# A change to a kernel

A Trainium2 kernel in raw Bass. Each change is traced through the code before it is run; then its result is given, and at the end why.

## The inputs

From the reference program:

~~~python
D_MODEL = 1024
BATCH = 1
SEQ = 512
DEPTH = 1
CHUNK = 64
LEFT_CHUNKS = 8
BAND = LEFT_CHUNKS + 1
EPS = 1e-5
D_FF = 2816
SSD_HEADS = 16
SSD_HEAD_DIM = 64
SSD_INNER = SSD_HEADS * SSD_HEAD_DIM
SSD_GROUPS = 2
SSD_STATE = 128
CONV_WIDTH = 4
CONV_DIM = SSD_INNER + 2 * SSD_GROUPS * SSD_STATE
ATT_HEADS = 8
ATT_HEAD_DIM = 64
ATT_INNER = ATT_HEADS * ATT_HEAD_DIM
MAX_REL = 256
MIX_WIDTH = SSD_INNER + ATT_INNER
PROJ_DIM = SSD_INNER + CONV_DIM + SSD_HEADS + 3 * ATT_INNER
DEPTH_2 = 2
PLE_DIM = 256
N_A_LAYERS = DEPTH_2 // 2
N_B_LAYERS = DEPTH_2 - N_A_LAYERS
GDN_HEADS = 8
GDN_HEAD_DIM = 128
GDN_WIDTH = GDN_HEADS * GDN_HEAD_DIM
GDN_CHUNK = 64
SB_HEADS = 8
SB_HEAD_DIM = 128
SB_WIDTH = SB_HEADS * SB_HEAD_DIM
SB_BLOCK = 128
FFN_HIDDEN = -(-8 * D_MODEL // (3 * 256)) * 256
EPS_2 = 1e-6
_drawn_inputs = setup_inputs
def setup_inputs(seed=0):
    out = dict(first_inputs(seed))
    for name, value in second_inputs(seed + 1).items():
        if name != "x":
            out[name + "_2"] = value
    return out
def setup_inputs(seed=0):
    import zlib
    import numpy as np
    out = dict(_drawn_inputs(seed))
    spreads = {}
    factors = {'ffn1_norm': 3.893,
     'ssd_norm': 3.308,
     'rel_bias': 8.0,
     'ffn2_norm': 6.852,
     'ln_mix_2': 3.123,
     'ln_ffn_2': 3.433,
     'ln_ple_2': 8.0,
     'gdn_norm_2': 5.903,
     'kv_norm_2': 5.655,
     'k_norm_2': 8.0,
     'sb_q_norm_2': 8.0}
    for name, (base, spread) in spreads.items():
        noise = np.random.default_rng([zlib.crc32(name.encode()), seed]).standard_normal(out[name].shape)
        drawn = base * np.exp(spread * noise) if base else spread * noise
        out[name] = __import__('jax').numpy.asarray(drawn.astype(out[name].dtype))
    for name, factor in factors.items():
        out[name] = (out[name] * factor).astype(out[name].dtype)
    return out
~~~

## The kernel

This version passes the check below. Parts that the changes do not touch are left out, as marked.

~~~python
from contextlib import ExitStack, contextmanager
import numpy as np
import concourse.bass as bass
from concourse import mybir
F32, F32R = mybir.dt.float32, mybir.dt.float32r
ALU, ACT, AX = mybir.AluOpType, mybir.ActivationFunctionType, mybir.AxisListType
P = 128
T = 512
NB = T // P
# ... lines 10 to 16 stand in the diff
REL = 256
GDN_HEADS = 8
EPS_1, EPS_2 = 1e-5, 1e-6
UNIT = 8 * P
W_SLOTS, RAW_SLOTS = 4, 2
# ... lines 22 to 25 left out
    plan, at = {}, 0
# ... lines 27 to 34 left out
COL, N_COL = column_plan()
LEVELS = (1, 2, 4, 8, 16, 32, 64)
MASKS = ["ident", "ones", "upper", "strict", "neg_tri", "neg_ones"] + [f"merge{b}" for b in LEVELS]
def constant_tiles():
    s, r = np.meshgrid(np.arange(P), np.arange(P), indexing="ij")
    tiles = [s == r, s >= 0, r >= s, r > s, -(s >= r).astype(np.float32), -np.ones((P, P))]
# ... lines 41 to 43 left out
class Walk:
    def __init__(self):
        self.unit = 0
        self.bank = 0
# ... lines 48 to 50 left out
        self.tiles = 0
        self.sums = 0
        self.norms = 0
        self.mids = 0
        self.gated = 0
        self.hups = 0
# ... lines 57 to 62 stand in the diff
        self.unit += count
        self.bank += count
        self.group ^= 1
        return at
    def square_layer(self, units):
        at = (self.unit, self.bank, self.group, self.prev_bank, self.squares)
# ... lines 69 to 74 left out
def each(eng, count, body, first=0, begin=0):
    at, end = begin + first, begin + count
    for u in range(begin, at):
        body(0, u)
    laps = (end - at) // 4
    if laps >= 2:
        with eng.Fori(0, laps) as i:
            for j in range(at, at + 4):
                body(i, j)
        at += laps * 4
    for u in range(at, end):
        body(0, u)
def tile_at(t, u):
    if isinstance(u, int):
        return t[:, u, :]
    return t[:, bass.ds(u, 1), :].rearrange("p a t -> p (a t)")
def col_at(t, u, n=1):
    return t[:, u:u + n] if isinstance(u, int) else t[:, bass.ds(u, n)]
FFN_UNITS = sum(2 * n + 2 * (n // 2) for n in HALVES)
AT_MIXER1 = FFN_UNITS
AT_MIXER2 = 2 * FFN_UNITS + 33 + 12
GATE_UNIT, OUT_UNIT = 25, 33
# ... lines 97 to 102 stand in the diff
    def place_of(item):
        return GATE_UNIT + item[1] if item[0] == "gate" else OUT_UNIT + 4 * item[1] + item[2]
    mixer2 = [24] + list(range(24)) + [place_of(item) for pair in FILLS + (TAIL2,) for item in pair]
# ... lines 106 to 112 left out
    order = list(range(count))
# ... lines 114 to 119 left out
        self.eng, self.sem, self.n, self.turn = eng, sem, 0, 0
# ... lines 121 to 136 left out
def build(nc, units, x_t, p_t, vectors, constants, rel_table, out_t):
    base = (nc.sbuf_base + 31) // 32 * 32
    limit = nc.sbuf_usable_end
    KB = 1024
    def place(name, at, shape, dtype=F32):
        size = int(np.prod(shape[1:])) * 4
        assert base + at + size <= limit, (name, base + at + size, limit)
        return nc.alloc_sbuf_tensor_at(name, shape, dtype, offset=base + at)
    with ExitStack() as ctx:
        def sem(name):
            return ctx.enter_context(nc.semaphore(name))
        raw = place("raw", 0, [P, RAW_SLOTS, UNIT])
        w_hi = place("w_hi", 8 * KB, [P, W_SLOTS, UNIT], F32R)
        w_lo = place("w_lo", 24 * KB, [P, W_SLOTS, UNIT], F32R)
        h = place("h", 40 * KB, [P, DK, T])
        x_hi = place("x_hi", 56 * KB, [P, DK, T], F32R)
        x_lo = place("x_lo", 72 * KB, [P, DK, T], F32R)
        mid_hi = place("mid_hi", 88 * KB, [P, 12, T], F32R)
        mid_lo = place("mid_lo", 112 * KB, [P, 12, T], F32R)
        rstd = place("rstd", 136 * KB, [P, T])
        sum_sq = place("sum_sq", 138 * KB, [P, T])
        sq = place("sq", 140 * KB, [P, 2, T])
        vec = place("vec", 144 * KB, [P, N_COL])
        assert N_COL <= 320
        const = place("const", 144 * KB + 1280, [P, len(MASKS), P])
        sel = place("sel", 144 * KB + 1280 + len(MASKS) * P * 4, [P, 40], F32R)
        XG, MID_HI, MID_LO = 56 * KB, 88 * KB, 112 * KB
        M = 152 * KB
        mask = {name: const[:, i, :] for i, name in enumerate(MASKS)}
# ... lines 166 to 172 stand in the diff
        r_fin = place("r_fin", MID_HI + 46 * KB, [P, T])
        qk = place("qk", M, [P, 8, T])
        v_tok = place("v_tok", M + 16 * KB, [P, NB, T])
        toep = place("toep", M + 24 * KB, [P, ATT_HEADS, T])
        bc = place("bc", M + 40 * KB, [P, 4, T])
        cs_row = place("cs_row", M + 48 * KB, [SSD_HEADS, T])
# ... lines 179 to 233 left out
        ps = ctx.enter_context(nc.psum_tensor("ps", [P, 8, T], F32))
# ... lines 235 to 237 left out
        s_w = [sem(f"unit_loaded_{i}") for i in range(RAW_SLOTS)]
        s_whi = sem("w_hi_ready")
        s_wlo = sem("w_lo_ready")
        s_used = sem("units_used")
        s_bank = sem("square_result_ready")
        s_free = sem("banks_free")
# ... lines 244 to 246 left out
        s_xlo = sem("x_lo_ready")
# ... lines 248 to 250 left out
        s_act1 = sem("gate_activated")
        s_prod = sem("gated_ready")
        s_mhi = sem("mid_hi_ready")
        s_mlo = sem("mid_lo_ready")
        s_dve = sem("vector_steps")
        s_act = sem("scalar_steps")
        s_hup = sem("h_updated")
        s_p = sem("p_loaded")
# ... lines 259 to 273 stand in the diff
            if w.norms == 0:
                pe.wait_ge(s_const2, 16)
            pe.wait_ge(s_sum, 8 * (w.norms + 1))
            nc.tensor.matmul(ps[:, bank, :], ones, sum_sq[:, :], start=True, stop=True).then_inc(s_msum, 1)
        def pe_column_layer(pe, w, count, after_first=None, x_hi=x_hi, x_lo=x_lo, sum_after=0):
            n0, b0, g = w.column_layer(count)
            def body(i, j):
                u, slot = i * 4 + j, (n0 + j) % W_SLOTS
                pe.wait_ge(s_wlo, n0 + u + 1)
                pe.wait_ge(s_free, b0 + u + 1)
                for k in range(DK):
                    if j == 0:
                        pe.wait_ge(s_xlo, w.tiles - DK + k + 1)
                    hi, lo = w_hi[:, slot, k * P:(k + 1) * P], w_lo[:, slot, k * P:(k + 1) * P]
                    out = ps[:, 4 * g + j % 4, :]
                    nc.tensor.matmul(out, hi, x_hi[:, k, :], start=(k == 0), stop=False)
                    nc.tensor.matmul(out, hi, x_lo[:, k, :], start=False, stop=False)
                    last = nc.tensor.matmul(out, lo, x_hi[:, k, :], start=False, stop=(k == DK - 1))
                last.then_inc(s_used, 1)
                if j == sum_after and after_first is not None:
                    after_first(4 * (g ^ 1))
            each(pe, count, body, first=sum_after + 1)
        def pe_square_half(pe, w, tiles, rhs, ready):
            n0, b0, g, prev, _ = w.square_layer(tiles // 2)
            for kp in range(tiles // 2):
                slot = (n0 + kp) % W_SLOTS
                pe.wait_ge(s_wlo, n0 + kp + 1)
                if kp == 0:
                    pe.wait_ge(s_free, prev + 4)
                for k2 in range(2):
                    k = 2 * kp + k2
                    ready(k)
                    r_hi, r_lo = rhs(k)
                    for m in range(4):
                        at = k2 * T + m * P
                        hi, lo = w_hi[:, slot, at:at + P], w_lo[:, slot, at:at + P]
                        out = ps[:, 4 * g + m, :]
                        nc.tensor.matmul(out, hi, r_hi, start=(k == 0), stop=False)
                        nc.tensor.matmul(out, hi, r_lo, start=False, stop=False)
                        last = nc.tensor.matmul(out, lo, r_hi, start=False, stop=(k == tiles - 1))
                        if k == tiles - 1 and m < 3:
                            last.then_inc(s_bank, 1)
                last.then_inc(s_used, 1)
        def wait_square(eng, layer, units_, m):
# ... lines 318 to 320 left out
            else:
                eng.wait_ge(s_used, n0 + units_)
        def act_round(act, i, n):
# ... lines 324 to 330 stand in the diff
            c = COL[gain][0] if gain else None
# ... lines 332 to 338 stand in the diff
                if squares:
                    if w.sums >= 2:
# ... lines 341 to 343 left out
                if gain == "final_mix":
# ... lines 345 to 347 left out
                    nc.scalar.activation(sq2[:, m % 2, :], h[:, m, :], ACT.Square, scale=vec[:, f:f + 1]).then_inc(s_sq2, 1)
        def dve_prep(dve, w, tiles, gain, squares=True, x_hi=x_hi, x_lo=x_lo):
            for m in tiles:
                if gain:
                    c = COL[gain][0] + m
                    dve.wait_ge(s_xhi, w.tiles + 1)
                    nc.vector.scalar_tensor_tensor(out=x_lo[:, m, :], in0=h[:, m, :], scalar=vec[:, c:c + 1],
                                                   in1=x_hi[:, m, :].bitcast(F32), op0=ALU.mult, op1=ALU.subtract).then_inc(s_xlo, 1)
                    w.tiles += 1
                if squares:
# ... lines 358 to 360 left out
                    else:
                        dve.wait_ge(s_sum, w.sums)
                        nc.vector.tensor_tensor(sum_sq[:, :], sum_sq[:, :], sq[:, m % 2, :], ALU.add).then_inc(s_sum, 1)
                    w.sums += 1
                if gain == "final_mix":
# ... lines 366 to 368 left out
                    else:
                        dve.wait_ge(s_sum2, m)
                        nc.vector.tensor_tensor(sum2[:, :], sum2[:, :], sq2[:, m % 2, :], ALU.add).then_inc(s_sum2, 1)
        def act_rstd(act, w, bank, eps):
            act.wait_ge(s_msum, w.norms + 1)
            nc.scalar.activation(rstd[:, :], ps[:, bank, :], ACT.Ln, bias=eps, scale=1.0 / D).then_inc(s_lnv, 1)
# ... lines 375 to 457 stand in the diff
                wait_square(dve, layer, units_, m)
                t = 4 * side + m
                nc.vector.scalar_tensor_tensor(out=h[:, t, :], in0=ps[:, 4 * layer[2] + m, :], scalar=scale, in1=h[:, t, :],
                                               op0=ALU.mult, op1=ALU.add).then_inc(s_free, 1)
                if prep and m:
                    dve_prep(dve, w, [t - 1], gain)
            if prep:
                dve_prep(dve, w, [4 * side + 3], gain)
# ... lines 466 to 489 left out
        s_col = sem("columns_ready")
        s_totp = sem("totals_in_psum")
# ... lines 492 to 498 stand in the diff
        s_dmin = sem("diagonal_exponents_ready")
        s_m = sem("decayed_cb_ready")
# ... lines 501 to 516 left out
        PAIR = {p_: n_ for n_, p_ in enumerate(pairs())}
# ... lines 518 to 520 left out
        def score_bank(ib):
            bank, at = ((1, 3 * P), (2, 0), (1, 0), (0, 0))[ib]
# ... lines 523 to 525 left out
        def pe_mixer1(pe, w):
            w.tiles += DK
            n0, b0, g = w.column_layer(9)
# ... lines 529 to 562 left out
            def values(p):
# ... lines 564 to 568 left out
                for a in range(NB):
                    first = PAIR[a, a]
# ... lines 571 to 589 left out
            def x_turn(m):
# ... lines 591 to 595 left out
                for a in range(NB):
                    last = nc.tensor.transpose(ps[:, XTURN, a * P:(a + 1) * P], xs[:, m, a * P:(a + 1) * P], ident)
# ... lines 598 to 604 stand in the diff
                    pe.wait_ge(s_conv, 11)
                else:
                    pe.wait_ge(s_dec, x - 1)
                nc.tensor.matmul(ps[:, SPREAD[x % 2], :], sel[0:64 + SSD_HEADS, x:x + 1].to_broadcast([64 + SSD_HEADS, P]), cs_parts[:, :],
                                 start=True, stop=True).then_inc(s_csb, 1)
            def y_pair(m):
                bank = Y_BANK[m % 2]
                pe.wait_ge(s_m, 2 * m + 2)
                pe.wait_ge(s_xdt, m + 1)
                if m == 0:
                    pe.wait_ge(s_mlo, mids + 4)
# ... lines 616 to 619 left out
                for a in range(NB):
                    for j in range(2):
                        slot, rows = (2 * m + j) % 4, slice(64 * j, 64 * j + 64)
                        last = nc.tensor.matmul(ps[rows, bank, a * P:(a + 1) * P], xdt[:, slot, a, :], decay[:, slot, a, :],
                                                start=(a == 0), stop=(a == NB - 1), skip_group_check=True)
                    for j in range(2):
                        slot, rows = (2 * m + j) % 4, slice(64 * j, 64 * j + 64)
# ... lines 627 to 1083 left out
        N_QKV = 25
# ... lines 1085 to 1139 left out
        LEVEL, MOVED, SETUP, SPARE = (1, 2), (3, 0), (4, 5), (6, 7)
# ... lines 1141 to 1144 left out
        SUM_BANK = (4, 5, 6, 7)
# ... lines 1146 to 1166 left out
        def level_out(j, part, b, c=None, side=None):
# ... lines 1168 to 1424 left out
        def act_mixer2(act, w, gain):
            n0, b0, g = w.column_layer(N_QKV)
            act_ahead(act, n0, 0, 0)
            act.wait_ge(s_msum, w.norms + 1)
            nc.scalar.activation(r_fin[:, :], ps[:, 4, :], ACT.Ln, bias=EPS_1, scale=1.0 / D).then_inc(s_lnv, 1)
# ... lines 1430 to 1438 stand in the diff
                x = 2 * p + j
                act.wait_ge(s_gbc, x + 1)
# ... lines 1441 to 1447 left out
                nc.scalar.activation(wide(gw["eg"][j]), ps[:, SETUP[j], :], ACT.Exp).then_inc(s_gem, 1)
            def norms(b):
# ... lines 1450 to 1452 left out
                scale = (128.0, 128.0 * EPS_2) if b < 2 else (1.0, EPS_2)
                bank = SUM_BANK[2 * (b % 2)]
# ... lines 1455 to 1579 left out
            layers = [w.square_layer(2), w.square_layer(2)]
# ... lines 1581 to 1589 left out
            for side in range(2):
                act_round(act, 0, n_t + 2 + side + AHEAD)
                act_prep(act, w, range(4 * side, 4 * side + 4), gain, lambda m: act.wait_ge(s_free, layers[side][1] + m % 4 + 5))
        def dve_mixer2(dve, w, ch, gain):
            n0, b0, g = w.column_layer(N_QKV)
            ch.step(nc.vector.memset(g_row[:, :], 0.0))
            nc.vector.memset(g_parts[:, :].bitcast(F32), 0.0)
            dve.wait_ge(s_rfin, 1)
            dve.wait_ge(s_msum2, 1)
# ... lines 1599 to 1605 stand in the diff
            wc = COL["gdn_conv"][0]
            def conv_tile(c, u, begin=0, end=5):
                out, cv = ps[:, u % 4, :], cv2[:, c % 4, :]
                tap = lambda q: vec[:, wc + 4 * c + q:wc + 4 * c + q + 1]
                if begin == 0:
                    dve.wait_ge(s_used, n0 + u + 1)
# ... lines 1612 to 1637 left out
                nc.vector.tensor_tensor(wide(gw["at"][j]), ps[:, SETUP[j], :], wide(gw["dm"][j]), ALU.mult).then_inc(s_gin, 1)
# ... lines 1639 to 1820 left out
        def pool_mixer2(pool, w, split_to):
# ... lines 1822 to 1837 left out
            for p in range(4):
                for n in range(6):
# ... lines 1840 to 1863 left out
                    if n == 5:
                        split_to(first + AHEAD + 3 * p + 2)
            split_to(first + AHEAD + 12)
            w.unit += 12
            w.square_layer(2)
            w.square_layer(2)
        s_gact = sem("embedding_gate_activated")
# ... lines 1871 to 1877 stand in the diff
            w.norms += 1
        def act_embed(act, w, gain):
            w.plo += 2
# ... lines 1881 to 1883 left out
            n0, b0, g = w.column_layer(8)
            act_ahead(act, n0, 0, 0)
            act_rstd(act, w, 4 * (g ^ 1), EPS_2)
            for u in range(8):
                if u:
                    act_ahead(act, n0, 0, u)
                act.wait_ge(s_free, b0 + u + 5)
                nc.scalar.activation(ff_gate[:, u % 2, :], ff_gate[:, u % 2, :], ACT.Sigmoid).then_inc(s_gact, 1)
                if gain is not None:
                    if u:
                        act_prep(act, w, [u - 1], gain, lambda m: act.wait_ge(s_hup, w.hups + m + 1), x_hi=mid_hi)
# ... lines 1895 to 1897 left out
        def dve_embed(dve, w, ch, gain):
# ... lines 1899 to 1904 left out
            n0, b0, g = w.column_layer(8)
# ... lines 1906 to 2323 left out
        def _(sp):
            def load(i, n, at=None):
                at = n if at is None else at
                unit = units[at] if isinstance(i, int) else units[bass.ds(i * 2 + at, 1), :, :].rearrange("a p n -> (a p) n")
                sp.dma_start(raw[:, n % 2, :], unit).then_inc(s_w[n % 2], 16)
            sp.dma_start(vec[:, :], vectors[:, :]).then_inc(s_const, 16)
            load(0, 0)
            for part in range(4):
                rows = slice(2 * part * P, 2 * (part + 1) * P)
                sp.dma_start(h[:, 2 * part:2 * part + 2, :], x_t[rows, :].rearrange("(k p) t -> p k t", p=P)).then_inc(s_x[part], 16)
                if part == 1:
                    load(0, 1)
            sp.wait_ge(s_wlo, 1)
# ... lines 2337 to 2357 stand in the diff
                sp.dma_start(out_t[rows, :].rearrange("(k p) t -> p k t", p=P), h[:, 2 * part:2 * part + 2, :]).then_inc(s_out, 16)
            sp.wait_ge(s_out, 64)
        @block.gpsimd
        def _(pool):
# ... lines 2362 to 2373 stand in the diff
                    w.column_layer(2 * tiles)
                    w.square_layer(tiles // 2)
# ... lines 2376 to 2380 left out
            ffn_walk()
            split_to(NREAL + AHEAD)
# ... lines 2383 to 2391 stand in the diff
            pe_mixer2(pe, w)
            pe_ffn(pe, w)
# ... lines 2394 to 2399 left out
        def _(act):
# ... lines 2401 to 2403 left out
            act_prep(act, w, range(4), "ffn1_norm", lambda m: act.wait_ge(s_x[m // 2], 16), squares=False)
            act_round(act, 0, 1)
# ... lines 2406 to 2442 stand in the diff
    from concourse import mybir as _mybir
    from concourse.bass_utils import run_bass_kernel_spmd as _run
# ... lines 2445 to 2453 left out
    def ffn_units(gate, up, down):
        parts, at = [], 0
        for tiles in HALVES:
            cols = slice(at * P, (at + tiles) * P)
# ... lines 2458 to 2481 left out
    vec = np.zeros((P, N_COL), np.float32)
    def put(name, block):
        at, n = COL[name]
# ... lines 2485 to 2512 left out
~~~

## The check

Each version is built for the chip and then run in the instruction-level simulator with its race detector on. The run must end, and the outputs must be finite and agree with the reference within bounds. A version can fail by a data race, a semaphore race, a deadlock, NaN or inf, wrong values, a read of memory that it has not written, or a refusal by the build. The simulator fills memory that was never written with NaN and refuses most reads of bytes that still belong to an earlier tile.

## Change 1, to the kernel above

~~~diff
--- before.py
+++ after.py
@@ -10,7 +10,9 @@
 D = 1024
 DK = D // P
 D_FF = 2816
-HALVES = (12, 10)
+HALVES = (6, 6, 6, 4)
+STRASSEN = (((4,), (0, 2, 4), (0, 2, 4), (0, 2)),) + (((2, 4), (0, 2, 4), (0, 2, 4), (0, 2)),) * 3
+HT = T // 2
 CONV = 4
 SSD_HEADS, SSD_DIM = 16, 64
 ATT_HEADS, ATT_DIM = 8, 64
@@ -57,6 +59,7 @@
         self.plo = 0
         self.batches = 0
         self.squared = 0
+        self.ffn = 0
     def column_layer(self, count):
         at = (self.unit, self.bank, self.group)
         self.prev_bank = self.bank
@@ -97,6 +100,17 @@
 FILLS = ((("gate", 0), ("gate", 1), ("gate", 2)), (("gate", 3), ("gate", 4), ("gate", 5)),
          (("out", 0, 0), ("out", 1, 0), ("gate", 6)), (("gate", 7), ("out", 0, 1), ("out", 1, 1)))
 AT_MIXER3 = AT_MIXER2 + 41 + FFN_UNITS + 10
+FFN_AT = (0, AT_MIXER1 + 45, AT_MIXER2 + 41, AT_MIXER3 + 32)
+def strassen_units():
+    gates = []
+    for start, layers in zip(FFN_AT, STRASSEN):
+        n = start
+        for tiles, picked in zip(HALVES, layers):
+            gates += [n + 2 * t for t in picked]
+            n += 3 * tiles
+    return gates
+S_GATES = strassen_units()
+S_OF = {n + side: x for x, n in enumerate(S_GATES) for side in range(2)}
 SB_FILLS = ((("v", 0), ("v", 1)), (("v", 2), ("v", 3)), (("out", 0, 0), ("out", 1, 0)), (("out", 0, 1), ("out", 1, 1)))
 TAIL2 = (("out", 0, 2), ("out", 1, 2), ("out", 0, 3), ("out", 1, 3))
 def unit_order(count):
@@ -166,7 +180,15 @@
         ident, ones = mask["ident"], mask["ones"]
         ff_gate = place("ff_gate", M, [P, 2, T])
         ff_up = place("ff_up", M + 4 * KB, [P, 2, T])
-        p_f = place("p_f", M + 8 * KB, [P, 2, T])
+        p_f = place("p_f", M + 48 * KB, [P, 2, T])
+        x_part = place("x_part", M, [P, 8, HT])
+        t_at = ((M + 8 * KB, M + 12 * KB), (MID_HI + 12 * KB, MID_LO + 12 * KB))
+        t_sum = [[place(f"t_sum{r}{i}", at, [P, 2, T]) for i, at in enumerate(t_at[r])] for r in range(2)]
+        t_lo = [[place(f"t_lo{r}{i}", at, [P, 2, T], F32R) for i, at in enumerate(t_at[r])] for r in range(2)]
+        t_hi = [place(f"t_hi{r}", M + (16 + 8 * r) * KB, [P, 4, T], F32R) for r in range(2)]
+        sx_sum = place("sx_sum", M + 32 * KB, [P, 4, 4, HT])
+        sx_lo = place("sx_lo", M + 32 * KB, [P, 4, 4, HT], F32R)
+        sx_hi = [place(f"sx_hi{i}", at + 16 * KB, [P, 2, 4, HT], F32R) for i, at in enumerate((MID_HI, MID_LO))]
         p_part = place("p_part", M + 16 * KB, [P, DK, T])
         sq2 = place("sq2", M + 16 * KB, [P, 2, T])
         sum2 = place("sum2", MID_HI + 44 * KB, [P, T])
@@ -259,15 +281,19 @@
         s_phi = sem("p_hi_ready")
         s_plo = sem("p_lo_ready")
         s_out = sem("out_written")
-        s_zero = sem("zeros_ready")
-        s_fold = sem("final_and_mix_gains_multiplied")
+        s_begun = sem("zeros_gains_and_selectors_ready")
         s_sq2 = sem("final_squares_ready")
         s_sum2 = sem("final_squares_summed")
         s_msum2 = sem("final_sum_over_features_ready")
-        s_rfin = sem("final_rstd_ready")
+        s_rfin = sem("final_rstd_and_mix_rstd_steps")
         s_var2 = sem("final_variance_ready")
-        s_ln2 = sem("final_log_variance_ready")
-        s_rmix = sem("mix_rstd_ready")
+        s_xpart = sem("x_parts_and_their_sums_hi_ready")
+        s_xsum = sem("x_sums_and_their_lo_ready")
+        s_tsum = sem("weight_sums_ready")
+        s_thi = sem("weight_sums_hi_ready")
+        s_tlo = sem("weight_sums_lo_ready")
+        s_prd = sem("strassen_products_ready")
+        s_sv = sem("strassen_steps")
         N_UNITS = units.shape[0]
         NREAL = N_UNITS - 4
         def pe_norm_sum(pe, w, bank):
@@ -324,7 +350,13 @@
             act.wait_ge(s_w[n % RAW_SLOTS], i * 32 + 16 * (n // RAW_SLOTS + 1))
             if n >= W_SLOTS:
                 act.wait_ge(s_used, i * 4 + (n + 1 - W_SLOTS))
-            nc.scalar.activation(w_hi[:, n % W_SLOTS, :], raw[:, n % RAW_SLOTS, :], ACT.Copy).then_inc(s_whi, 1)
+            begin = T if n - 1 in S_GATES else 0
+            nc.scalar.activation(w_hi[:, n % W_SLOTS, begin:], raw[:, n % RAW_SLOTS, begin:], ACT.Copy).then_inc(s_whi, 1)
+            if begin:
+                x = S_OF[n]
+                for part in range(2):
+                    act.wait_ge(s_tsum, 4 * x + 3 + part)
+                    nc.scalar.activation(t_hi[x % 2][:, 2 * part:2 * part + 2, :], t_sum[x % 2][part][:, :, :], ACT.Copy).then_inc(s_thi, 1)
         def act_ahead(act, n0, i, j):
             act_round(act, i, n0 + j + AHEAD)
         def act_prep(act, w, tiles, gain, ready, squares=True, x_hi=x_hi):
@@ -332,7 +364,7 @@
             for m in tiles:
                 ready(m)
                 if gain == "final_mix" and m == 0:
-                    act.wait_ge(s_fold, 1)
+                    act.wait_ge(s_begun, 2)
                 if gain:
                     nc.scalar.activation(x_hi[:, m, :], h[:, m, :], ACT.Copy, scale=vec[:, c + m:c + m + 1]).then_inc(s_xhi, 1)
                     w.tiles += 1
@@ -375,83 +407,255 @@
             act.wait_ge(s_lnv, w.norms + 1)
             nc.scalar.activation(rstd[:, :], rstd[:, :], ACT.Exp, scale=-0.5).then_inc(s_rstd, 1)
             w.norms += 1
+        def pe_strassen(pe, x, n, need, g):
+            a, b, c = ps[:, 4 * g, 0:HT], ps[:, 4 * g, HT:T], ps[:, 4 * g + 1, 0:HT]
+            gate, up, r = n % W_SLOTS, (n + 1) % W_SLOTS, x % 2
+            def product(out, slot, at, moving, start, done):
+                for k in range(4):
+                    cols = slice((at + k) * P, (at + k + 1) * P)
+                    hi, lo = w_hi[:, slot, cols], w_lo[:, slot, cols]
+                    m_hi, m_lo = moving(k)
+                    nc.tensor.matmul(out, hi, m_hi, start=(start and k == 0), stop=False, skip_group_check=True)
+                    nc.tensor.matmul(out, hi, m_lo, start=False, stop=False, skip_group_check=True)
+                    last = nc.tensor.matmul(out, lo, m_hi, start=False, stop=(k == 3), skip_group_check=True)
+                last.then_inc(done, 1)
+            def sum_product(out, i, moving, start):
+                for k in range(4):
+                    cols = slice(k * P, (k + 1) * P)
+                    hi, lo = t_hi[r][:, i, cols], t_lo[r][i // 2][:, i % 2, cols]
+                    m_hi, m_lo = moving(k)
+                    nc.tensor.matmul(out, hi, m_hi, start=(start and k == 0), stop=False, skip_group_check=True)
+                    nc.tensor.matmul(out, hi, m_lo, start=False, stop=False, skip_group_check=True)
+                    last = nc.tensor.matmul(out, lo, m_hi, start=False, stop=(k == 3), skip_group_check=True)
+                last.then_inc(s_prd, 1)
+            def plain(k0, begin):
+                return lambda k: (x_hi[:, k0 + k, begin:begin + HT], x_lo[:, k0 + k, begin:begin + HT])
+            def summed(i):
+                return lambda k: (sx_hi[k // 2][:, k % 2, i, :], sx_lo[:, k, i, :])
+            pe.wait_ge(s_wlo, n + 1)
+            pe.wait_ge(s_free, need)
+            product(a, gate, 0, plain(0, 0), True, s_prd)
+            pe.wait_ge(s_tlo, 2 * x + 1)
+            sum_product(b, 1, summed(1), False)
+            pe.wait_ge(s_free, need + 1)
+            sum_product(c, 0, summed(0), True)
+            pe.wait_ge(s_tlo, 2 * x + 2)
+            pe.wait_ge(s_sv, 7 * x + 2)
+            sum_product(b, 2, summed(2), False)
+            product(a, gate, 4, plain(4, 0), False, s_used)
+            pe.wait_ge(s_sv, 7 * x + 3)
+            sum_product(b, 3, plain(4, HT), False)
+            pe.wait_ge(s_wlo, n + 2)
+            pe.wait_ge(s_sv, 7 * x + 4)
+            product(c, up, 4, summed(3), False, s_used)
         def pe_ffn(pe, w, sum_after=0):
             for half, tiles in enumerate(HALVES):
                 if half == 0:
                     w.tiles += DK
-                    pe_column_layer(pe, w, 2 * tiles, lambda bank: pe_norm_sum(pe, w, bank), sum_after=sum_after)
-                    w.norms += 1
-                else:
-                    pe_column_layer(pe, w, 2 * tiles)
+                n0, b0, g = w.column_layer(2 * tiles)
+                picked = STRASSEN[w.ffn][half]
+                for t in range(tiles):
+                    if t in picked:
+                        x = S_OF[n0 + 2 * t]
+                        if half == 0:
+                            pe.wait_ge(s_xsum, 15 * w.ffn + 15)
+                        pe_strassen(pe, x, n0 + 2 * t, b0 + 2 * t + 1, g)
+                        continue
+                    for u in (2 * t, 2 * t + 1):
+                        slot = (n0 + u) % W_SLOTS
+                        pe.wait_ge(s_wlo, n0 + u + 1)
+                        pe.wait_ge(s_free, b0 + u + 1)
+                        for k in range(DK):
+                            if half == 0 and u == 0:
+                                pe.wait_ge(s_xlo, w.tiles - DK + k + 1)
+                            hi, lo = w_hi[:, slot, k * P:(k + 1) * P], w_lo[:, slot, k * P:(k + 1) * P]
+                            out = ps[:, 4 * g + u % 4, :]
+                            nc.tensor.matmul(out, hi, x_hi[:, k, :], start=(k == 0), stop=False)
+                            nc.tensor.matmul(out, hi, x_lo[:, k, :], start=False, stop=False)
+                            last = nc.tensor.matmul(out, lo, x_hi[:, k, :], start=False, stop=(k == DK - 1))
+                        last.then_inc(s_used, 1)
+                        if half == 0 and u == sum_after:
+                            pe_norm_sum(pe, w, 4 * (g ^ 1))
+                            w.norms += 1
                 mids = w.mids
                 for side in range(2):
                     pe_square_half(pe, w, tiles, lambda k: (mid_hi[:, k, :], mid_lo[:, k, :]),
                                    lambda k: pe.wait_ge(s_mlo, mids + k + 1))
                 w.mids += tiles
-        def act_ffn(act, w, eps, gain, load_p=None, early=0):
+            w.ffn += 1
+        def act_x_parts(act, w, own):
+            c = COL[own][0]
+            for k in range(4):
+                nc.scalar.activation(x_part[:, 2 * k, :], h[:, k, 0:HT], ACT.Copy, scale=vec[:, c + k:c + k + 1]).then_inc(s_xpart, 1)
+                nc.scalar.activation(x_part[:, 2 * k + 1, :], h[:, 4 + k, HT:T], ACT.Copy, scale=vec[:, c + 4 + k:c + 5 + k]).then_inc(s_xpart, 1)
+        def act_x_sums(act, w):
+            for i in range(2):
+                act.wait_ge(s_xsum, 15 * w.ffn + 9 + 2 * i + 2)
+                nc.scalar.activation(sx_hi[i][:, :, :, :].rearrange("p a b t -> p (a b t)"),
+                                     sx_sum[:, 2 * i:2 * i + 2, :, :].rearrange("p a b t -> p (a b t)"), ACT.Copy).then_inc(s_xpart, 1)
+        def act_ffn(act, w, eps, own, gain, load_p=None, late=False):
+            act_x_parts(act, w, own)
             for half, tiles in enumerate(HALVES):
                 n0, b0, g = w.column_layer(2 * tiles)
-                ahead = early if half == 0 else 0
-                for u in range(ahead):
-                    act_ahead(act, n0, 0, u)
+                picked = STRASSEN[w.ffn][half]
+                ahead = 0
                 if half == 0:
-                    act_rstd(act, w, 4 * (g ^ 1), eps)
+                    ahead = 3
+                    act_ahead(act, n0, 0, 0)
+                    act_x_sums(act, w)
+                    act_ahead(act, n0, 0, 1)
+                    if late:
+                        act_ahead(act, n0, 0, 2)
+                        act_rstd(act, w, 4 * (g ^ 1), eps)
+                    else:
+                        act_rstd(act, w, 4 * (g ^ 1), eps)
+                        act_ahead(act, n0, 0, 2)
                     if load_p is not None:
                         act.dma_start(p_f[:, :, :], p_t[load_p].rearrange("(k p) t -> p k t", p=P)).then_inc(s_p, 16)
                 mids, gated = w.mids, w.gated
-                def body(i, j):
-                    if j >= ahead:
-                        act_ahead(act, n0, i, j)
-                    pair, done = j // 2 % 2, i * 2 + j // 2
-                    if j % 2 == 0:
-                        act.wait_ge(s_free, i * 4 + (b0 + j + 5))
-                        nc.scalar.activation(ff_gate[:, pair, :], ff_gate[:, pair, :], ACT.Silu).then_inc(s_act1, 1)
-                    else:
-                        act.wait_ge(s_prod, gated + done + 1)
-                        nc.scalar.activation(tile_at(mid_hi, done), ff_up[:, pair, :], ACT.Copy).then_inc(s_mhi, 1)
-                each(act, 2 * tiles, body, first=max(1, ahead))
-                if half == 1 and load_p is not None:
+                for t in range(tiles):
+                    pair = t % 2
+                    if 2 * t >= ahead:
+                        act_ahead(act, n0, 0, 2 * t)
+                    act.wait_ge(s_free, b0 + 2 * t + 5)
+                    nc.scalar.activation(ff_gate[:, pair, :], ff_gate[:, pair, :], ACT.Silu).then_inc(s_act1, 1)
+                    if 2 * t + 1 >= ahead:
+                        act_ahead(act, n0, 0, 2 * t + 1)
+                    act.wait_ge(s_prod, gated + t + 1)
+                    product = ps[:, 4 * g + 1, :] if t in picked else ff_up[:, pair, :]
+                    nc.scalar.activation(mid_hi[:, t, :], product, ACT.Copy).then_inc(s_mhi, 1)
+                if half == 3 and load_p is not None:
                     act.wait_ge(s_p, 16 * (w.plo // 2 + 1))
                     for k in range(2):
-                        nc.scalar.activation(mid_hi[:, 10 + k, :], p_f[:, k, :], ACT.Copy).then_inc(s_phi, 1)
+                        nc.scalar.activation(mid_hi[:, 4 + k, :], p_f[:, k, :], ACT.Copy).then_inc(s_phi, 1)
                 w.mids += tiles
                 w.gated += tiles
                 for side in range(2):
                     layer = w.square_layer(tiles // 2)
                     for kp in range(tiles // 2):
                         act_ahead(act, layer[0], 0, kp)
-                    if half == 1:
+                    if half == 3:
                         act_prep(act, w, range(4 * side, 4 * side + 4), gain,
                                  lambda m: act.wait_ge(s_free, layer[1] + m % 4 + 5))
-        def dve_ffn(dve, w, scale, gain, split_p=False):
+            w.ffn += 1
+        def dve_weight_sums(dve, x):
+            n, r = S_GATES[x], x % 2
+            gate, up = raw[:, n % RAW_SLOTS, :], raw[:, (n + 1) % RAW_SLOTS, :]
+            t1, t2 = t_sum[r][0][:, 0, :], t_sum[r][0][:, 1, :]
+            t3, t4 = t_sum[r][1][:, 0, :], t_sum[r][1][:, 1, :]
+            for unit in (n, n + 1):
+                dve.wait_ge(s_w[unit % RAW_SLOTS], 16 * (unit // RAW_SLOTS + 1))
+            if x >= 2:
+                dve.wait_ge(s_used, S_GATES[x - 2] + 2)
+            nc.vector.tensor_tensor(t1, up[:, 0:T], gate[:, 0:T], ALU.subtract).then_inc(s_tsum, 1)
+            nc.vector.tensor_tensor(t3, up[:, 0:T], up[:, T:2 * T], ALU.subtract).then_inc(s_tsum, 1)
+            dve.wait_ge(s_tsum, 4 * x + 1)
+            nc.vector.tensor_tensor(t2, up[:, T:2 * T], t1, ALU.subtract).then_inc(s_tsum, 1)
+            dve.wait_ge(s_tsum, 4 * x + 3)
+            nc.vector.tensor_tensor(t4, gate[:, T:2 * T], t2, ALU.subtract).then_inc(s_tsum, 1)
+        def dve_x_sums(dve, w, own):
+            c, f = COL[own][0], w.ffn
+            for k in range(4):
+                dve.wait_ge(s_xpart, 10 * f + 2 * k + 2)
+                gain = vec[:, c + k:c + k + 1]
+                nc.vector.scalar_tensor_tensor(out=sx_sum[:, k, 0, :], in0=h[:, k, HT:T], scalar=gain, in1=x_part[:, 2 * k + 1, :],
+                                               op0=ALU.mult, op1=ALU.add).then_inc(s_xsum, 1)
+                nc.vector.scalar_tensor_tensor(out=sx_sum[:, k, 2, :], in0=h[:, k, HT:T], scalar=gain, in1=x_part[:, 2 * k, :],
+                                               op0=ALU.mult, op1=ALU.subtract).then_inc(s_xsum, 1)
+            dve.wait_ge(s_xsum, 15 * f + 8)
+            nc.vector.tensor_tensor(sx_sum[:, :, 1, :], sx_sum[:, :, 0, :], x_part[:, 0:8:2, :], ALU.subtract).then_inc(s_xsum, 1)
+            dve.wait_ge(s_xsum, 15 * f + 9)
+            for k in range(4):
+                nc.vector.scalar_tensor_tensor(out=sx_sum[:, k, 3, :], in0=h[:, 4 + k, 0:HT], scalar=vec[:, c + 4 + k:c + 5 + k],
+                                               in1=sx_sum[:, k, 1, :], op0=ALU.mult, op1=ALU.subtract).then_inc(s_xsum, 1)
+        def dve_x_sums_lo(dve, w):
+            for i in range(2):
+                dve.wait_ge(s_xpart, 10 * w.ffn + 8 + i + 1)
+                nc.vector.tensor_tensor(sx_lo[:, 2 * i:2 * i + 2, :, :].rearrange("p a b t -> p (a b t)"),
+                                        sx_sum[:, 2 * i:2 * i + 2, :, :].rearrange("p a b t -> p (a b t)"),
+                                        sx_hi[i][:, :, :, :].rearrange("p a b t -> p (a b t)").bitcast(F32), ALU.subtract).then_inc(s_xsum, 1)
+        def dve_ffn(dve, w, scale, own, gain, split_p=False):
+            dve_x_sums(dve, w, own)
             for half, tiles in enumerate(HALVES):
                 n0, b0, g = w.column_layer(2 * tiles)
+                picked = STRASSEN[w.ffn][half]
                 if half == 0:
                     dve.wait_ge(s_rstd, w.norms + 1)
                     w.norms += 1
                 mids, gated = w.mids, w.gated
-                def body(i, j):
-                    u, pair, done = i * 4 + j, j // 2 % 2, i * 2 + j // 2
+                def plain(t):
+                    pair, u = t % 2, 2 * t
                     dve.wait_ge(s_used, n0 + u + 1)
-                    if j % 2 == 0:
-                        nc.vector.tensor_tensor(ff_gate[:, pair, :], ps[:, 4 * g + j % 4, :], rstd[:, :], ALU.mult).then_inc(s_free, 1)
+                    nc.vector.tensor_tensor(ff_gate[:, pair, :], ps[:, 4 * g + u % 4, :], rstd[:, :], ALU.mult).then_inc(s_free, 1)
+                    if half == 0 and t == picked[0] - 2:
+                        dve_weight_sums(dve, S_OF[n0 + 2 * picked[0]])
+                    if half == 0 and t == 0:
+                        dve_x_sums_lo(dve, w)
+                    dve.wait_ge(s_used, n0 + u + 2)
+                    nc.vector.tensor_tensor(ff_up[:, pair, :], ps[:, 4 * g + u % 4 + 1, :], rstd[:, :], ALU.mult).then_inc(s_free, 1)
+                    dve.wait_ge(s_act1, gated + t + 1)
+                    dve.wait_ge(s_free, b0 + u + 6)
+                    nc.vector.tensor_tensor(ff_up[:, pair, :], ff_up[:, pair, :], ff_gate[:, pair, :], ALU.mult).then_inc(s_prod, 1)
+                def plain_lo(t):
+                    dve.wait_ge(s_mhi, mids + t + 1)
+                    nc.vector.tensor_tensor(mid_lo[:, t, :], ff_up[:, t % 2, :], mid_hi[:, t, :].bitcast(F32), ALU.subtract).then_inc(s_mlo, 1)
+                def strassen_first(t):
+                    x = S_OF[n0 + 2 * t]
+                    a, b = ps[:, 4 * g, 0:HT], ps[:, 4 * g, HT:T]
+                    p1, u2 = ff_gate[:, 0, 0:HT], ff_up[:, 0, 0:HT]
+                    dve.wait_ge(s_prd, 5 * x + 1)
+                    nc.vector.tensor_copy(p1, a).then_inc(s_sv, 1)
+                    dve.wait_ge(s_prd, 5 * x + 2)
+                    dve.wait_ge(s_sv, 7 * x + 1)
+                    nc.vector.tensor_tensor(u2, b, p1, ALU.add).then_inc(s_sv, 1)
+                def strassen_rest(t):
+                    n = n0 + 2 * t
+                    x = S_OF[n]
+                    b, c, d = ps[:, 4 * g, HT:T], ps[:, 4 * g + 1, 0:HT], ps[:, 4 * g + 1, HT:T]
+                    gate, up = ps[:, 4 * g, :], ps[:, 4 * g + 1, :]
+                    p1, u2, u3 = ff_gate[:, 0, 0:HT], ff_up[:, 0, 0:HT], ff_up[:, 0, HT:T]
+                    dve.wait_ge(s_prd, 5 * x + 4)
+                    nc.vector.tensor_tensor(u3, b, p1, ALU.add).then_inc(s_sv, 1)
+                    dve.wait_ge(s_sv, 7 * x + 3)
+                    nc.vector.tensor_tensor(d, c, u3, ALU.add).then_inc(s_sv, 1)
+                    if t + 2 in picked:
+                        dve_weight_sums(dve, x + 1)
+                    dve.wait_ge(s_prd, 5 * x + 5)
+                    nc.vector.tensor_tensor(b, b, p1, ALU.add).then_inc(s_sv, 1)
+                    dve.wait_ge(s_sv, 7 * x + 5)
+                    nc.vector.tensor_tensor(ff_gate[:, 0, :], gate, rstd[:, :], ALU.mult).then_inc(s_free, 1)
+                    dve.wait_ge(s_used, n + 2)
+                    nc.vector.tensor_tensor(c, c, u2, ALU.add).then_inc(s_sv, 1)
+                    dve.wait_ge(s_sv, 7 * x + 6)
+                    nc.vector.tensor_tensor(up, up, rstd[:, :], ALU.mult).then_inc(s_sv, 1)
+                    dve.wait_ge(s_act1, gated + t + 1)
+                    dve.wait_ge(s_sv, 7 * x + 7)
+                    nc.vector.tensor_tensor(up, up, ff_gate[:, 0, :], ALU.mult).then_inc(s_prod, 1)
+                    dve.wait_ge(s_mhi, mids + t + 1)
+                    nc.vector.tensor_tensor(mid_lo[:, t, :], up, mid_hi[:, t, :].bitcast(F32), ALU.subtract).then_inc(s_mlo, 1)
+                    dve.wait_ge(s_mlo, mids + t + 1)
+                    dve.sem_inc(s_free, 1)
+                for t in range(tiles):
+                    if t in picked:
+                        strassen_first(t)
+                        if t and t - 1 not in picked:
+                            plain_lo(t - 1)
+                        strassen_rest(t)
                     else:
-                        nc.vector.tensor_tensor(ff_up[:, pair, :], ps[:, 4 * g + j % 4, :], rstd[:, :], ALU.mult).then_inc(s_free, 1)
-                        dve.wait_ge(s_act1, gated + done + 1)
-                        dve.wait_ge(s_free, b0 + u + 5)
-                        nc.vector.tensor_tensor(ff_up[:, pair, :], ff_up[:, pair, :], ff_gate[:, pair, :], ALU.mult).then_inc(s_prod, 1)
-                        dve.wait_ge(s_mhi, mids + done + 1)
-                        nc.vector.tensor_tensor(tile_at(mid_lo, done), ff_up[:, pair, :], tile_at(mid_hi, done).bitcast(F32),
-                                                ALU.subtract).then_inc(s_mlo, 1)
-                each(dve, 2 * tiles, body)
-                if half == 1 and split_p:
+                        plain(t)
+                        if t + 1 not in picked:
+                            plain_lo(t)
+                if half == 3 and split_p:
                     dve.wait_ge(s_phi, w.plo + 2)
                     for k in range(2):
-                        nc.vector.tensor_tensor(mid_lo[:, 10 + k, :], p_f[:, k, :], mid_hi[:, 10 + k, :].bitcast(F32), ALU.subtract).then_inc(s_plo, 1)
+                        nc.vector.tensor_tensor(mid_lo[:, 4 + k, :], p_f[:, k, :], mid_hi[:, 4 + k, :].bitcast(F32), ALU.subtract).then_inc(s_plo, 1)
                 w.mids += tiles
                 w.gated += tiles
                 for side in range(2):
-                    dve_add_to_h(dve, w, tiles // 2, side, scale, gain, half == 1)
+                    dve_add_to_h(dve, w, tiles // 2, side, scale, gain, half == 3)
+                    if side == 0 and half < 3:
+                        dve_weight_sums(dve, S_OF[n0 + 3 * tiles])
+            w.ffn += 1
         def dve_add_to_h(dve, w, units_, side, scale, gain, prep=True):
             layer = w.square_layer(units_)
             for m in range(4):
@@ -492,7 +696,6 @@
         s_tot = sem("totals_ready")
         s_bias = sem("decay_biases_ready")
         s_csb = sem("cumsum_broadcast")
-        s_sel = sem("row_selectors_ready")
         s_csp = sem("cumsum_parts_ready")
         s_gpt = sem("gdn_row_parts_ready")
         s_dec = sem("decay_ready")
@@ -598,7 +801,7 @@
                 last.then_inc(s_xtp, 1)
             def broadcast(x):
                 if x == 0:
-                    pe.wait_ge(s_sel, 1)
+                    pe.wait_ge(s_begun, 3)
                     pe.wait_ge(s_csp, 3)
                     pe.wait_ge(s_pt, 24)
                 elif x == 1:
@@ -1430,9 +1633,9 @@
             act.wait_ge(s_lnv, w.norms + 1)
             nc.scalar.activation(r_fin[:, :], r_fin[:, :], ACT.Exp, scale=-0.5).then_inc(s_rfin, 1)
             act.wait_ge(s_var2, 2)
-            nc.scalar.activation(rstd[:, :], rstd[:, :], ACT.Ln, bias=EPS_2, scale=1.0 / D).then_inc(s_ln2, 1)
-            act.wait_ge(s_ln2, 1)
-            nc.scalar.activation(rstd[:, :], rstd[:, :], ACT.Exp, scale=-0.5).then_inc(s_rmix, 1)
+            nc.scalar.activation(rstd[:, :], rstd[:, :], ACT.Ln, bias=EPS_2, scale=1.0 / D).then_inc(s_rfin, 1)
+            act.wait_ge(s_rfin, 2)
+            nc.scalar.activation(rstd[:, :], rstd[:, :], ACT.Exp, scale=-0.5).then_inc(s_rfin, 1)
             w.norms += 1
             ch = w.act_steps
             def decays(p, j):
@@ -1599,7 +1802,7 @@
             nc.vector.tensor_tensor(rstd[:, :], ps[:, 5, :], r_fin[:, :], ALU.mult).then_inc(s_var2, 1)
             dve.wait_ge(s_var2, 1)
             nc.vector.tensor_tensor(rstd[:, :], rstd[:, :], r_fin[:, :], ALU.mult).then_inc(s_var2, 1)
-            dve.wait_ge(s_rmix, 1)
+            dve.wait_ge(s_rfin, 3)
             nc.vector.tensor_tensor(rstd[:, :], rstd[:, :], r_fin[:, :], ALU.mult).then_inc(s_rstd, 1)
             w.norms += 1
             dve.wait_ge(s_rstd, w.norms)
@@ -1871,7 +2074,7 @@
         def pe_embed(pe, w):
             for side in range(2):
                 plo = w.plo
-                pe_square_half(pe, w, 2, lambda k: (mid_hi[:, 10 + k, :], mid_lo[:, 10 + k, :]), lambda k: pe.wait_ge(s_plo, plo + k + 1))
+                pe_square_half(pe, w, 2, lambda k: (mid_hi[:, 4 + k, :], mid_lo[:, 4 + k, :]), lambda k: pe.wait_ge(s_plo, plo + k + 1))
             w.plo += 2
             w.tiles += DK
             pe_column_layer(pe, w, 8, lambda bank: pe_norm_sum(pe, w, bank))
@@ -2337,21 +2540,11 @@
             load(0, 2)
             sp.dma_start(const[:, :, :], constants[:, :, :]).then_inc(s_const2, 16)
             order = unit_order(N_UNITS)
-            n = 3
-            while n < N_UNITS:
-                run = 1
-                while n + run < N_UNITS and order[n + run] == order[n] + run:
-                    run += 1
-                if run >= 8:
-                    with sp.Fori(0, run // 2) as i:
-                        for j in (n, n + 1):
-                            sp.wait_ge(s_wlo, i * 2 + (j - 1))
-                            load(i, j, order[j])
-                    n += run // 2 * 2
-                else:
-                    sp.wait_ge(s_wlo, n - 1)
-                    load(0, n, order[n])
-                    n += 1
+            for n in range(3, N_UNITS):
+                sp.wait_ge(s_wlo, n - 1)
+                if n - 2 in S_OF:
+                    sp.wait_ge(s_tsum, 4 * S_OF[n - 2] + 4)
+                load(0, n, order[n])
             for part in range(4):
                 sp.wait_ge(s_hup, 16 + 2 * (part + 1))
                 rows = slice(2 * part * P, 2 * (part + 1) * P)
@@ -2362,12 +2555,17 @@
             w = Walk()
             pool_at = [0]
             def split_to(end):
-                n0 = pool_at[0]
-                def body(i, j):
-                    n = n0 + j
-                    pool.wait_ge(s_whi, i * 4 + (n + 1))
-                    nc.gpsimd.tensor_tensor(w_lo[:, n % W_SLOTS, :], raw[:, n % RAW_SLOTS, :], w_hi[:, n % W_SLOTS, :].bitcast(F32), ALU.subtract).then_inc(s_wlo, 1)
-                each(pool, end - n0, body)
+                for n in range(pool_at[0], end):
+                    begin = T if n - 1 in S_GATES else 0
+                    pool.wait_ge(s_whi, n + 1)
+                    nc.gpsimd.tensor_tensor(w_lo[:, n % W_SLOTS, begin:], raw[:, n % RAW_SLOTS, begin:], w_hi[:, n % W_SLOTS, begin:].bitcast(F32),
+                                            ALU.subtract).then_inc(s_wlo, 1)
+                    if begin:
+                        x = S_OF[n]
+                        for part in range(2):
+                            pool.wait_ge(s_thi, 2 * x + part + 1)
+                            nc.gpsimd.tensor_tensor(t_lo[x % 2][part][:, :, :], t_sum[x % 2][part][:, :, :],
+                                                    t_hi[x % 2][:, 2 * part:2 * part + 2, :].bitcast(F32), ALU.subtract).then_inc(s_tlo, 1)
                 pool_at[0] = end
             def ffn_walk():
                 for tiles in HALVES:
@@ -2383,9 +2581,9 @@
         @block.tensor
         def _(pe):
             w = Walk()
-            pe.wait_ge(s_zero, 1)
+            pe.wait_ge(s_begun, 1)
             for _ in range(4):
-                nc.tensor.matmul(ps[:, 7, :], ff_up[:, 0, 0:P], ff_up[:, 0, :], start=True, stop=True)
+                nc.tensor.matmul(ps[:, 7, :], p_f[:, 0, 0:P], p_f[:, 0, :], start=True, stop=True)
             pe_ffn(pe, w, 2)
             pe_mixer1(pe, w)
             pe_ffn(pe, w)
@@ -2406,37 +2604,37 @@
             act_prep(act, w, range(4, 8), "ffn1_norm", lambda m: act.wait_ge(s_x[m // 2], 16), squares=False)
             act_round(act, 0, 2)
             act_prep(act, w, range(8), None, lambda m: None)
-            act_ffn(act, w, EPS_1, "mix_norm", early=2)
+            act_ffn(act, w, EPS_1, "ffn1_norm", "mix_norm", late=True)
             act_mixer1(act, w, "ffn2_norm")
-            act_ffn(act, w, EPS_1, "final_mix")
+            act_ffn(act, w, EPS_1, "ffn2_norm", "final_mix")
             act_mixer2(act, w, "ln_ffn0")
-            act_ffn(act, w, EPS_2, "ln_ple0", 0)
+            act_ffn(act, w, EPS_2, "ln_ffn0", "ln_ple0", 0)
             act_embed(act, w, "kv_norm")
             act_mixer3(act, w, "ln_ffn1")
-            act_ffn(act, w, EPS_2, "ln_ple1", 1)
+            act_ffn(act, w, EPS_2, "ln_ffn1", "ln_ple1", 1)
             act_embed(act, w, None)
         @block.vector
         def _(dve):
             w = Walk()
             ch = Chain(dve, s_dve)
-            nc.vector.memset(ff_up[:, 0, :], 0.0).then_inc(s_zero, 1)
+            nc.vector.memset(p_f[:, 0, :], 0.0).then_inc(s_begun, 1)
             for b in range(4):
                 nc.vector.memset(rcol[:, b:b + 1], 0.0).then_inc(s_free, 1)
             dve.wait_ge(s_const, 16)
             dve_prep(dve, w, range(8), "ffn1_norm", squares=False)
             dve_prep(dve, w, range(8), None)
             a_, b_, c_ = (COL[name][0] for name in ("final_norm", "ln_mix0", "final_mix"))
-            nc.vector.tensor_tensor(vec[:, c_:c_ + 8], vec[:, a_:a_ + 8], vec[:, b_:b_ + 8], ALU.mult).then_inc(s_fold, 1)
+            nc.vector.tensor_tensor(vec[:, c_:c_ + 8], vec[:, a_:a_ + 8], vec[:, b_:b_ + 8], ALU.mult).then_inc(s_begun, 1)
             dve.wait_ge(s_const2, 16)
-            nc.vector.tensor_tensor(sel[:, :], ident[:, 0:40], ident[:, 64:104], ALU.add).then_inc(s_sel, 1)
-            dve_ffn(dve, w, 0.5, "mix_norm")
+            nc.vector.tensor_tensor(sel[:, :], ident[:, 0:40], ident[:, 64:104], ALU.add).then_inc(s_begun, 1)
+            dve_ffn(dve, w, 0.5, "ffn1_norm", "mix_norm")
             dve_mixer1(dve, w, ch, "ffn2_norm")
-            dve_ffn(dve, w, 0.5, "final_mix")
+            dve_ffn(dve, w, 0.5, "ffn2_norm", "final_mix")
             dve_mixer2(dve, w, ch, "ln_ffn0")
-            dve_ffn(dve, w, 1.0, "ln_ple0", True)
+            dve_ffn(dve, w, 1.0, "ln_ffn0", "ln_ple0", True)
             dve_embed(dve, w, ch, "kv_norm")
             dve_mixer3(dve, w, ch, "ln_ffn1")
-            dve_ffn(dve, w, 1.0, "ln_ple1", True)
+            dve_ffn(dve, w, 1.0, "ln_ffn1", "ln_ple1", True)
             dve_embed(dve, w, ch, None)
 def kernel(**inputs):
     import concourse.bacc as _bacc
~~~

### Trace

1. Diff, in order.
- `HALVES` becomes (6,6,6,4). `STRASSEN`, `HT`, `w.ffn`, `S_GATES` and `S_OF` are new.
- `p_f` moves to M+48K. `x_part`, `t_sum`/`t_lo`, `t_hi`, `sx_sum`/`sx_lo` and `sx_hi` are placed.
- Five semaphores are merged or removed (`s_begun`, `s_rfin`) and seven others are added.
- `act_round` and `split_to` handle half units plus weight sums. `pe_strassen` is new, and `pe_ffn`, `act_ffn` and `dve_ffn` are rewritten.
- The `s_sel` and `s_rmix` waits are renamed. The embed p tiles move from 10+k to 4+k. The sp loads are flattened with an `s_tsum` wait. The warm-up matmuls read `p_f`.

2. Unit numbers. A half uses 3·tiles units, so an FFN is 66, the same as `FFN_UNITS`. Starts are 0, AT_MIXER1+45, AT_MIXER2+41 and AT_MIXER3+32. Picked counts are 1+3+3+2=9, then 10 each. `S_OF[n0 + 3 * tiles]` is the next half's t=0 gate, and 0 is in every later `picked`. All picked t are even, so 2t%4=0 and banks 4g, 4g+1 match `need = b0+2t+1`.

3. Algebra, with G1,G2,U1,U2 against B11,B12,B21,B22. t1=U1-G1, t2=U2-t1, t3=U1-U2, t4=G2-t2; s0=B12+B22, s1=s0-B11, s2=B12-B11, s3=B21-s1.
- a = G1B11+G2B21.
- b = t2s1+t3s2+t4B22+P1 = G1s2+G2B22+G1B11 = G1B12+G2B22.
- d = t1s0+t2s1+t3s2+P1 = U1B12+U2B22.
- c = t1s0+U2s3+t2s1+P1 = U1B11+U2B21.
The values are right.

4. PSUM bits. Does b accumulate on old data, since `sum_product(b, 1, ..., False)` never starts? The Trainium skill's PSUM page says a first matmul clears the bits of the whole 2 KiB bank, and a's start precedes b in the same bank, so b overwrites. The later `start=False` products add. c starts bank 4g+1; d is written only by VectorE, and no later start touches it.

5. Counts. `s_prd`: a, b, c, b, b = 5 per x. `s_sv`: p1, u2, u3, d, b, c, up = 7. `s_tsum`: t1, t3, t2, t4; ScalarE waits 4x+3 for t1,t2 and 4x+4 for t3,t4. `s_xpart` is 8+2=10. `s_xsum` is 8+1+4+2=15; ScalarE's waits for 11 and 13 cover k=0,1 and k=2,3. `s_free` gets one at the gate multiply and one at `dve.sem_inc(s_free, 1)`, which follows a wait for `mid_lo`. Every count agrees.

6. Bytes. `x_part` is 8K at M, over `ff_gate`/`ff_up`; `plain(0)` overwrites it after VectorE's own sums read it. `t_sum[0]` is M+8..16K, `t_hi` M+16..32K, `sx_sum` M+32..48K, `p_f` M+48..52K. `t_sum[1]` lies at 12..16K of each mid buffer and `sx_hi` at 16..24K; six mid tiles end at 12K. The end of `p_f` is 204·1024=208896 against 212992 less the base, leaving 4096 less the base. The base is not printed.

7. Do mixer or embed tenants collide? `sq2` (M+16K) and `sum2` (`mid_lo` byte 20K) are written in half 3's preparation, after that half's column products have left PE; no weight sums follow there. The embed's `mid_hi[4]` write waits `s_hup`, which follows PE's p products in PE's order. `x_part` is written after `act_prep` of tile 7 has seen the mixer's last h update. Hidden mixer tensors are not judged.

8. Deadlock, FFN 0, gate unit 8. The start-up rounds suggest an AHEAD of 3, whose definition is left out. `plain(2)` issues the sums inside; load(9) needs `s_wlo` 8, hence round 7, which ScalarE issues at t=2 start with `s_used` 4. Round 9 at t=3 needs `s_tsum` 3 and 4, already issued. Closed.
Middle, tiles=6: the sums for n0+18 need load n0+19, `s_wlo` n0+18, hence round n0+17, issued in side 0 needing `s_used` n0+14. They stand after side 0's adds, so they can run; ScalarE's round n0+19 waits for them afterwards.
Inside a half: `strassen_rest(t)` sums for n+4 need round n+3, issued at ScalarE's t start and needing `s_used` n. Later FFNs' half 0: round n0+5 is issued after `act_rstd`, and VectorE needs rstd and unit n0's product before the sums. Last load: n-2 in `S_OF` waits for sums already reachable.

9. Buffer reuse. Raw slots: `sp.wait_ge(s_tsum, 4 * S_OF[n - 2] + 4)` covers both gate and up. t buffers: `s_used` S_GATES[x-2]+2 is PE's last product of x-2. Up slots leave columns 0:T unwritten in `w_hi`, and `product(c, up, 4, ...)` reads from column 512 only. `plain_lo(t-1)` uses pair 1 while `strassen_first` writes pair 0, so they do not meet.

10. Operands. Each new VectorE op has at most one PSUM input, such as b with p1, c with u3 or u2, `up` with `rstd`, `ff_gate` or `mid_hi`. GpSimd touches only SBUF. PSUM writes are fp32.

11. Same-bank access. After product a raises `s_prd` 5x+1, VectorE copies a from bank 4g columns 0:256. PE waits only `s_tlo` 2x+1 and writes b, columns 256:512 of that bank. Again, VectorE's u3 reads b after 5x+4 while `product(a, gate, 4, ...)` writes a. No bytes overlap: each b rewrite waits `s_sv` 7x+2 and 7x+3, and c's waits 7x+4. Yet the skill's PSUM page says two engines in one bank and quadrant collide at any address. By bytes the access is ordered; by bank it is not, and nothing printed closes it. Whether the detector judges PSUM by bank for a write beside a read of other columns is not settled by these lines.

12. Merged semaphores. `s_begun` is raised only by VectorE (1 zeros, 2 gains, 3 selectors), and the waits ask 1, 2 and 3. `s_rfin` is raised only by ScalarE, with waits 1, 2, 3. The warm-up reads `p_f` after its memset.

13. Weighing. Values, counts, slots and waits all close. The riskiest new access is a's copy beside b's products in bank 4g. Byte by byte it is closed by `pe.wait_ge(s_sv, 7 * x + 2)` and its neighbours; a bank-level check would call it B. The forecast leans to a pass, with that as the main doubt.

Verdict before the run: it passes the check (chance of passing: 64 in 100).

### Result

The version failed with a data race.

~~~text
PsumBankConflict: PSUM bank conflict (core 0): PE WRITE(ps) and the earlier DVE READ(ps) both use PSUM bank 0, partitions 0-31, and nothing orders them: the earlier instruction is DVE instruction #58 and engine PE is only synchronized with DVE instructions through #53.
Prior Instruction I-20417 : DVE TensorCopy wait:S[strassen_products_ready]>=1 out=[dt.float32@ff_gate_63_set:[[1024, 128], [1, 256]]] in=[dt.float32@ps_set:[[4096, 128], [1, 256]]]  update:S[strassen_steps]++1
Current Instruction I-2509 :  PE Matmult wait:S[weight_sums_lo_ready]>=1 out=[dt.float32@ps_set+256:[[4096, 128], [1, 256]]] in=[dt.float32r@sx_hi0_79_set+256:[[2048, 128], [1, 256]], dt.float32r@t_hi0_75_set+512:[[2048, 128], [1, 128]]] start_tensor_calc=False stop_tensor_calc=False tile_size=(128, 128) tile_position=(0, 0) 
~~~

## Trying a fix

Step 11 found it. DVE #58, the TensorCopy behind `strassen_products_ready` >= 1, reads bank 0; PE's Matmult at `ps_set+256` waits only for `weight_sums_lo_ready`, leaving PE synchronized through #53. The step's second pair, `u3`'s read beside `product(a, gate, 4, ...)`, needs the same ordering.

~~~diff
--- before.py
+++ after.py
@@ -437,4 +437,5 @@
             product(a, gate, 0, plain(0, 0), True, s_prd)
             pe.wait_ge(s_tlo, 2 * x + 1)
+            pe.wait_ge(s_sv, 7 * x + 1)
             sum_product(b, 1, summed(1), False)
             pe.wait_ge(s_free, need + 1)
@@ -443,6 +444,6 @@
             pe.wait_ge(s_sv, 7 * x + 2)
             sum_product(b, 2, summed(2), False)
+            pe.wait_ge(s_sv, 7 * x + 3)
             product(a, gate, 4, plain(4, 0), False, s_used)
-            pe.wait_ge(s_sv, 7 * x + 3)
             sum_product(b, 3, plain(4, HT), False)
             pe.wait_ge(s_wlo, n + 2)
~~~

The wait for 7x+1 puts the copy of `a` before the first write of `b`; the wait for 7x+3, moved up, puts the read for `u3` before the second product of `a`. Both steps need only products that PE has already issued, so no cycle of waits forms, and no count or byte changes. The main doubt is a second fault in left-out mixer tenants or in the new unit schedule, hidden by this early stop. Chance of passing: 70 in 100.

The patched version failed with a data race.

~~~text
RaceCondition: Single-core race (core 0)
WRITE(t_lo10_73) without proper synchronization with prior op READ(t_sum10_69) which is DVE instruction #80, but this WRITE is only synchronized with DVE instructions through #79.
Prior Instruction I-20505 : DVE TensorTensor wait:S[weight_sums_ready]>=7 out=[dt.float32@t_sum11_70_set+512:[[1024, 128], [1, 512]]] in=[dt.float32@raw_49_set+512:[[2048, 128], [1, 512]], dt.float32@t_sum10_69_set+512:[[1024, 128], [1, 512]]] op=AluOpType.subtract  update:S[weight_sums_ready]++1
Current Instruction I-1122 :  PL TensorTensor wait:S[weight_sums_hi_ready]>=3 out=[dt.float32r@t_lo10_73_set:[[1024, 128], [1, 1024]]] in=[dt.float32@t_sum10_69_set:[[1024, 128], [1, 1024]], dt.float32@t_hi1_76_set:[[2048, 128], [1, 1024]]] op=AluOpType.subtract  update:S[weight_sums_lo_ready]++1
~~~

### A second try, on top of the first

The bank fault named first is gone; the run now reaches a race that the early stop hid. With x=1, r=1, DVE #80 is the `t4` subtract of `dve_weight_sums`: its wait for `weight_sums_ready` >= 7 is 4x+3, and it reads `t2` in `t_sum10`. ScalarE's part 0 copy also waits only for 4x+3, then raises `s_thi` to 3. Pool waits for that 3 and writes `t_lo10` over `t_sum10`, placed at the same bytes, so `t2` may be overwritten before `t4` has read it. Pool is synchronized through #79, the `t2` subtract. The change's aliasing and split bring this about. Pool must also wait for `t4`, 4x+4. Waiting there suffices, because ScalarE's copy only reads. Part 1 has this order already through ScalarE's 4x+4.

~~~diff
--- before.py
+++ after.py
@@ -2564,4 +2564,5 @@
                     if begin:
                         x = S_OF[n]
+                        pool.wait_ge(s_tsum, 4 * x + 4)
                         for part in range(2):
                             pool.wait_ge(s_thi, 2 * x + part + 1)
~~~

Pool now writes `t_lo` only after all four sums of that x, and every increment of `s_tsum` comes from VectorE in order, so the count is exact. VectorE issues `t4` straight after `t2` and waits on nothing from Pool between them, so no new cycle arises. `sx_lo` is written over `sx_sum` only after the counted sums. What remains is another fault in later layers, above all where new tiles share bytes with left-out mixer tenants. Chance of passing: 66 in 100.

The patched version passed the check.

The passing run confirms both orders: with bank 4g against VectorE's two reads, and `t_lo` after `t4`. The patches cure both faults, though the patched version was not run on a chip. PE gives up running those products beside the reads; the moved wait was not tested alone. The first try's statement that both steps "need only products that PE has already issued" is false: `plain_lo(t - 1)` before `u3` waits for ScalarE's `s_mhi`.

## Why change 1 failed

The rule that decides the first fault, no two engines unordered in one bank and quadrant whatever the columns, stands in the Trainium skill's PSUM page. That page measured `PSUM_COLLISION` and mostly wrong reads, so a chip is harmed when the accesses overlap. The earlier kernel gave each unit of an FFN's column layer its own bank, `4 * g + j % 4`, and signalled VectorE only after its last product.

The second fault's rule: an in-place overwrite must follow every reader of its source, not just the one that raised the awaited count. Before the change no weight sums existed, so no `t_lo` lay on a source that VectorE still read.

The trace in hindsight. Step 11 found the exact pair and the rule, then left open whether the detector judges by bank. Step 13 turned that doubt into a pass and leaned on `pe.wait_ge(s_sv, 7 * x + 2)`. That line protects the bytes of `a` from PE's second `a` product, but it stands after `sum_product(b, 1, summed(1), False)`, so it cannot order that product by bank. The page that step 11 cites says any address in the bank, so the pair should have been weighed as a likely race.

Step 9 missed the second race, which the run after the first try showed. It checked reuse between sums x-2 and x, never the in-place overwrite of `t_sum` by `t_lo` within x, so step 13's statement that slots and waits all close is false too. The patched version closes it with `pool.wait_ge(s_tsum, 4 * x + 4)`.

To carry over. When a change signals VectorE between products of one PSUM bank, require each following PE write to the quadrants of that bank that VectorE reads, at any column, to wait for VectorE's read. Where a lo part overwrites its source in place, check that every other reader of the source has finished.
